# A change to a kernel

A Trainium2 kernel in raw Bass. Each change is traced through the code before it is run; then its result is given, and at the end why.

## The inputs

From the reference program:

~~~python
D_MODEL = 1024
BATCH = 1
SEQ = 512
DEPTH = 2
CHUNK = 64
HEAD_DIM = 64
ROT_DIM = HEAD_DIM // 4
ROPE_THETA = 500000.0
N_HEADS_A = 6
N_HEADS_B = 5
N_HEADS_C = 5
WIDTH_A = N_HEADS_A * HEAD_DIM
WIDTH_B = N_HEADS_B * HEAD_DIM
WIDTH_C = N_HEADS_C * HEAD_DIM
MIX_WIDTH = WIDTH_A + WIDTH_B + WIDTH_C
IDX_HEADS = 8
IDX_DIM = 64
TOPK_MAX = 256
PREV_CHUNKS = 8
BAND = (PREV_CHUNKS + 1) * CHUNK
REL_CLIP = 128
Q_BLOCK = 128
N_BRANCH = 3
FFN_HIDDEN = -(-8 * D_MODEL // (3 * 256)) * 256
RMS_EPS = 1e-6
FORGET_BIAS_LO = 2.0
FORGET_BIAS_HI = 6.0
SPLIT_SIZES = (WIDTH_A, WIDTH_A, WIDTH_A, IDX_HEADS * IDX_DIM, IDX_DIM, IDX_HEADS,
               3 * WIDTH_B, 3 * WIDTH_C, N_HEADS_C, N_BRANCH * D_MODEL)
IN_WIDTH = sum(SPLIT_SIZES)
CTX_LEN = 256
GRID_W = 64
POOL_WIDTH = 512
POOL_WINDOWS = (2, 4, 8, 16)
POOL_GROUPS = len(POOL_WINDOWS)
POOL_GC = POOL_WIDTH // POOL_GROUPS
N_HEADS = 4
V_DIM = 2 * HEAD_DIM
QK_WIDTH = N_HEADS * 2 * HEAD_DIM
ROPE_BASE = 10000.0
def setup_inputs(seed=0):
    out = dict(first_inputs(seed))
    for name, value in second_inputs(seed + 1).items():
        if name != "x":
            out[name + "_2"] = value
    return out
def setup_inputs(seed=0):
    import zlib
    import numpy as np
    out = dict(_drawn_inputs(seed))
    spreads = {}
    factors = {'ada_b': 3.679,
     'norm1_g': 4.099,
     'rel_bias': 3.373,
     'g_mix_2': 7.047,
     'g_mlp_2': 3.836,
     'lam_q2_2': 5.216,
     'g_subln_2': 8.0}
    for name, (base, spread) in spreads.items():
        noise = np.random.default_rng([zlib.crc32(name.encode()), seed]).standard_normal(out[name].shape)
        drawn = base * np.exp(spread * noise) if base else spread * noise
        out[name] = __import__('jax').numpy.asarray(drawn.astype(out[name].dtype))
    for name, factor in factors.items():
        out[name] = (out[name] * factor).astype(out[name].dtype)
    return out
~~~

## The kernel

This version passes the check below. Parts that the changes do not touch are left out, as marked.

~~~python
from contextlib import ExitStack, contextmanager
import numpy as np
import concourse.bass as bass
from concourse import mybir
from concourse.alu_op_type import AluOpType as ALU
F32 = mybir.dt.float32
F32R = mybir.dt.float32r
BF16 = mybir.dt.bfloat16
I32 = mybir.dt.int32
ACT = mybir.ActivationFunctionType
AX = mybir.AxisListType
P = 128
D = 1024
KT = D // P
T = 512
TT = T // P
TC = 256
TA = TC + T
HD = 64
CHUNK = 64
EPS = 1e-6
NEG = -1.0e30
TAKEN = -3.0e38
TOPK = min(256, T // 4)
HA, HB, HC, HI = 6, 5, 5, 8
WA, WB, WC = HA * HD, HB * HD, HC * HD
OQA, OKA, OVA = 0, WA, 2 * WA
OQI = 3 * WA
OKI = OQI + HI * HD
OWI = OKI + HD
OB = OWI + HI
OC = OB + 3 * WB
OF = OC + 3 * WC
OG = OF + HC
INW = OG + 3 * D
FFN = -(-8 * D // 768) * 256
TILES = ([OQA + P * i for i in range(6)] + [OQI + P * i for i in range(4)] + [OKI]
# ... lines 38 to 40 left out
REL = 128
NH2 = 4
POOLW = 512
WINDOWS = (2, 4, 8, 16)
INW2 = 2048
DFF = 4 * D
DEPTH = 2
PAD = 8
UPAD = TA + 4 * PAD
REL_ROW = 512
SLOT = 9 * 2 * P
CREDIT = 4096
class Progress:
    def __init__(self, nc, sem, engine=None, step=1):
        self.sem, self.step, self.steps = sem, step, 0
        self.count = CREDIT
        (engine or nc.sync).sem_inc(sem, self.count)
    def after(self, instruction):
        instruction.then_inc(self.sem, self.step)
        self.builder.waiting.pop(id(self.engine), None)
        self.count = self.count + self.step
        self.steps += self.step
        return (self, self.count, self.steps)
class Buffer:
    def __init__(self, writer):
        self.writer, self.last = writer, []
class Builder:
    def __init__(self, nc, plan):
        self.nc, self.plan, self.n_loops = nc, plan, 0
        self.ctx = ExitStack()
        self.marks = []
        self.counters, self.seen, self.waiting = [], {}, {}
        self.pe = self.counter("pe_done", nc.tensor)
        self.act = self.counter("act_done", nc.scalar)
        self.dve = self.counter("dve_done", nc.vector)
        self.pool = self.counter("pool_done", nc.gpsimd)
        self.held = self.ctx.enter_context(nc.semaphore("held"))
    def counter(self, name, engine=None, step=1):
        c = Progress(self.nc, self.ctx.enter_context(self.nc.semaphore(name)), engine, step)
        c.engine, c.builder = engine, self
        self.counters.append(c)
        return c
    def wait(self, engine, *tokens):
        for token in tokens:
            if token is None:
                continue
            if isinstance(token, list):
                self.wait(engine, *token)
                continue
            counter, count, steps = token
            key = (id(engine), id(counter))
            if steps is not None and key in self.seen and self.seen[key] >= steps:
                continue
            waiting = self.waiting.setdefault(id(engine), set())
            if not isinstance(count, int) and id(counter) in waiting:
                self.hold(engine)
                waiting.clear()
            engine.wait_ge(counter.sem, count)
            waiting.add(id(counter))
            if not isinstance(count, int) and engine not in (self.nc.tensor, self.nc.scalar):
                self.hold(engine)
                waiting.clear()
            if steps is not None:
                self.seen[key] = steps
    def mark(self, name):
        self.marks.append((name, self.nc.next_id()))
    def hold(self, engine):
        engine.sem_inc(self.held, 1)
    def acquire(self, buffer):
        self.wait(buffer.writer, *buffer.last)
    @contextmanager
    def loop(self, trips, buffers, engines=None):
        key = self.n_loops
        self.n_loops += 1
        plan = self.plan.get(key, {})
        start = [(c, c.count, c.steps) for c in self.counters]
        at = {id(c): n for n, (c, _, _) in enumerate(start)}
        delta = plan.get("delta", [0] * len(start))
        ends = plan.get("ends", [None] * len(buffers))
        for b, end in zip(buffers, ends):
            met = {at_end: c.steps + off - delta[at_end] for at_end, off in end or [] for c in [self.counters[at_end]]}
            if not plan or not all(at[id(c)] in met and steps <= met[at[id(c)]] for c, _, steps in b.last):
                self.acquire(b)
        if engines is None:
            self.hold(self.nc.tensor)
        before = [b.last for b in buffers]
        seen = dict(self.seen)
        kw = {} if engines is None else {"engines": engines}
        with self.nc.Fori(0, trips, **kw) as i:
            self.seen = {}
            for (c, count, _), d in zip(start, delta):
                if d:
                    c.count = count + i * d
            carried = []
            for b, end in zip(buffers, ends):
                if end is not None:
                    b.last = [(start[n][0], start[n][1] + i * delta[n] + (off - delta[n]), start[n][2] + off - delta[n])
                              for n, off in end]
                else:
                    b.last = list(b.last)
                carried.append(b.last)
            yield i
            found = [c.steps - s for c, _, s in start]
            now = []
            for b, was in zip(buffers, carried):
                now.append(None if b.last is was else
                           [(at[id(c)], steps - start[at[id(c)]][2]) for c, _, steps in b.last])
            self.plan[key] = {"delta": found, "ends": now}
        for (c, count, steps), d in zip(start, found):
            c.count = count + trips * d
            c.steps = steps + trips * d
        for b, end, was in zip(buffers, now, before):
            b.last = was if end is None else [
                (start[n][0], start[n][1] + (trips - 1) * found[n] + off,
                 start[n][2] + (trips - 1) * found[n] + off) for n, off in end]
        self.seen = seen
def dyn(ap, index):
    if isinstance(index, int):
        return ap[:, index]
    got = ap[:, bass.ds(index, 1)]
    if len(got.shape) == 3:
        return got.rearrange("p a n -> p (a n)")
    return got
def program(nc, plan, a, n_first=2, n_second=2):
    b = Builder(nc, plan)
    tensor, vector, scalar, gpsimd, sync = nc.tensor, nc.vector, nc.scalar, nc.gpsimd, nc.sync
    pe, act, dve, pool = b.pe, b.act, b.dve, b.pool
    names = {}
    def sb(scope, name, shape, dt=F32):
        names[name] = names.get(name, 0) + 1
        if names[name] > 1:
            name = f"{name}_{names[name]}"
        return scope.enter_context(nc.sbuf_tensor(name, shape, dt))
    top = b.ctx
    X = sb(top, "x", [P, KT, TA])
    raw = sb(top, "raw_weights", [P, 2, SLOT])
    whi = sb(top, "weights_hi", [P, 2, SLOT], F32R)
    wlo = sb(top, "weights_lo", [P, 2, SLOT], F32R)
    cst = sb(top, "constants", [P, 6, P])
    ident, perm, meanm, dup, dupperm, sel = (cst[:, n, :] for n in range(6))
    identb = sb(top, "identity_bf16", [P, P], BF16)
    causal = sb(top, "causal_bf16", [P, P], BF16)
    eps = sb(top, "eps", [P, 1])
    cond = sb(top, "cond", [P, KT, 32])
    mod = sb(top, "mod", [P, 48, 3])
    ada_bias = sb(top, "ada_bias", [P, 48])
    ada_rows = sb(top, "ada_rows", [P, 2, 256])
    col = sb(top, "norm_columns", [P, 2, KT, 3])
    small = sb(top, "small", [P, 16, 4])
    psum = top.enter_context(nc.psum_tensor("psum", [P, 8 * 512], F32))
    bank = [psum[:, 512 * n:512 * n + 512] for n in range(8)]
    bank_use = [Buffer(tensor) for _ in range(8)]
    arrived = [b.counter(f"weights_arrived{r}", step=16) for r in range(2)]
    loaded = [b.counter(f"small_load{n}", step=16) for n in range(8)]
    loads = [0]
    raw_use = [Buffer(sync), Buffer(sync)]
    split_use = [Buffer(gpsimd), Buffer(gpsimd)]
    ring, split_ring = [0], [0]
    def load(dst, src):
        loads[0] += 1
        return loaded[loads[0] % 8].after(scalar.dma_start(dst, src))
    def fetch(kt, cols, pieces):
        r = ring[0] % 2
        ring[0] += 1
        view = raw[:, r, 0:kt * cols].rearrange("p (k n) -> p k n", k=kt)
        b.acquire(raw_use[r])
        for ks, cs, rows, src in pieces:
            token = arrived[r].after(sync.dma_start(view[0:rows, ks, cs], src))
        return r, view, token
    def weights(kt, cols, pieces):
        from_, _, token = fetch(kt, cols, pieces)
        n = kt * cols
        r = split_ring[0] % 2
        split_ring[0] += 1
        b.acquire(split_use[r])
        b.wait(gpsimd, token)
        hi_done = pool.after(gpsimd.tensor_scalar(whi[:, r, 0:n], raw[:, from_, 0:n], 1.0, 1.0, ALU.mult, ALU.mult))
        b.wait(gpsimd, hi_done)
        done = pool.after(gpsimd.tensor_tensor(wlo[:, r, 0:n], raw[:, from_, 0:n], whi[:, r, 0:n].bitcast(F32),
                                               ALU.subtract))
        raw_use[from_].last = [done]
        hi = whi[:, r, 0:n].rearrange("p (k n) -> p k n", k=kt)
        lo = wlo[:, r, 0:n].rearrange("p (k n) -> p k n", k=kt)
        return r, hi, lo, done
    def rows_of(w, l, r0, kt, c0, cols):
        if l is None:
            v = w[r0:r0 + kt * P] if isinstance(r0, int) else w[bass.ds(r0, kt * P)]
        else:
            v = w[bass.ds(l, 1)].rearrange("l r c -> (l r) c") if not isinstance(l, int) else w[l]
            v = v[r0:r0 + kt * P] if isinstance(r0, int) else v[bass.ds(r0, kt * P)]
        v = v.rearrange("(k p) c -> p k c", p=P)
        return v[:, :, c0:c0 + cols] if isinstance(c0, int) else v[:, :, bass.ds(c0, cols)]
    def matrix(w, l, c0, cols, kt=KT, r0=0):
        return weights(kt, cols, [(slice(0, kt), slice(0, cols), P, rows_of(w, l, r0, kt, c0, cols))])
    def product(out, stationary, moving, first, last):
        (sh, sl), (mh, ml) = stationary, moving
        tensor.matmul(out, sh, mh, start=first, stop=False)
        tensor.matmul(out, sh, ml, start=False, stop=False)
        return tensor.matmul(out, sl, mh, start=False, stop=last)
# ... lines 240 to 242 left out
    t_const = load(cst[:], a["consts"])
    t_x = load(X[:, :, TC:TA], a["x_t"].rearrange("(k p) t -> p k t", p=P))
    t_ctx = load(X[:, :, 0:TC], a["ctx_t"].rearrange("(k p) t -> p k t", p=P))
    with ExitStack() as s:
        cm = sb(s, "causal_f32", [P, P])
        t_cm = load(cm[:], a["causal"])
# ... lines 249 to 255 left out
    START = t_init
    def all_done(*engines):
        for e in engines:
            for c in (pe, act, dve):
                if c.steps:
                    b.wait(e, (c, c.count, c.steps))
    def condition(sources):
        with ExitStack() as s:
            cin = sb(s, "cond_in", [P, 3, KT])
            sg = sb(s, "cond_sigmoid", [P, 3, KT])
            all_done(scalar, vector)
            t = [load(cin[:, m, :], src) for m, src in enumerate(sources)]
            z = dve.after(vector.memset(cond[:], 0.0))
            m = len(sources)
            b.wait(scalar, t)
            t = act.after(scalar.activation(sg[:, 0:m, :], cin[:, 0:m, :], ACT.Sigmoid))
            b.wait(vector, t, z)
            for n in range(m):
                dve.after(vector.tensor_tensor(cond[:, :, n], cin[:, n, :], sg[:, n, :], ALU.mult))
            all_done(scalar, tensor)
    def ada_first():
        with ExitStack() as s:
            rows = sb(s, "ada_rows", [P, 2, 512])
            m = 3
            row_use = Buffer(scalar)
            row_use.last = [(dve, dve.count, dve.steps)]
            t_b = load(ada_bias[:], a["ada_b_cols"][0])
            b.wait(vector, t_b)
            with b.loop(2, [*raw_use, *bank_use[0:4], row_use]) as i:
                for half in range(2):
                    b.acquire(bank_use[half])
# ... lines 287 to 316 left out
                    if half == 1:
                        row_use.last = [t_cols]
            all_done(vector, scalar, tensor)
    def ada_steps(slots, row_banks, col_bank):
        n = len(slots)
        calls = iter(range(n + 2))
        row_use = [Buffer(scalar), Buffer(scalar)]
        t_rows, t_copy = {}, {}
        def step():
            c = next(calls, None)
            if c is None:
                return
            if 1 <= c <= n:
                q = (c - 1) % 2
                bk = row_banks[(c - 1) % len(row_banks)]
                b.wait(scalar, t_rows[c - 1])
                b.acquire(row_use[q])
# ... lines 334 to 379 left out
    def ada_slots(layer, j0, j1):
        return [(layer + j // 24, j % 24) for j in range(j0, j1)]
    def load_bias(layer, with_next):
        all_done(scalar)
        for l_, c0, c1 in ((layer, 16, 48), (layer + 1, 0, 16))[0:1 + with_next]:
            src = a["ada_b_cols"][l_] if isinstance(l_, int) else \
                a["ada_b_cols"][bass.ds(l_, 1)].rearrange("l p n -> (l p) n")
            b.wait(vector, load(ada_bias[:, c0:c1], src[:, c0:c1]))
    def norm_scales(g, sc, sh, m):
        b.wait(vector, (dve, dve.count, dve.steps))
        t = dve.after(vector.scalar_tensor_tensor(out=col[:, 0, :, m], in0=mod[:, sc * 8:sc * 8 + 8, m], scalar=1.0,
                                                  in1=g, op0=ALU.add, op1=ALU.mult))
        t = dve.after(vector.tensor_copy(col[:, 1, :, m], mod[:, sh * 8:sh * 8 + 8, m]))
        return t
# ... lines 394 to 407 left out
    def inverse_root(t, x0, x1, tmp, bk):
        rstd = tmp["rstd"][:, 0:x1 - x0]
        b.wait(scalar, t)
        b.acquire(tmp["rstd_use"])
        t = act.after(scalar.activation(rstd, bank[bk][:, 0:x1 - x0], ACT.Sqrt, bias=eps[:, 0:1]))
        bank_use[bk].last = [t]
        b.wait(vector, t)
        t = dve.after(vector.reciprocal(rstd, rstd))
        b.wait(vector, t)
        return rstd
    def norm_buffers(s):
        return {"rstd": sb(s, "rstd", [P, 512]), "work": sb(s, "norm_work", [P, 4, 512]),
                "sq_use": [Buffer(scalar), Buffer(scalar)], "rstd_use": Buffer(scalar)}
    h_ready = {}
    def norm(segments, hh, hl, ada_parts):
        with ExitStack() as s:
            tmp = norm_buffers(s)
            scaled = tmp["work"]
            use = [Buffer(vector) for _ in range(4)]
            all_done(scalar, vector, tensor)
            for seg, (x0, x1, h0, m) in enumerate(segments):
                n = x1 - x0
                step = ada_steps(ada_parts[seg], (0, 1), 2)
                step()
                step()
                t = squares(x0, x1, tmp, 7 - seg)
                step()
                rstd = inverse_root(t, x0, x1, tmp, 7 - seg)
                for u_ in use:
                    u_.last = [t]
                th = {}
                for k in range(KT + 1):
                    if k < KT:
                        u = scaled[:, k % 4, 0:n]
                        b.acquire(use[k % 4])
                        t = dve.after(vector.scalar_tensor_tensor(out=u, in0=X[:, k, x0:x1], scalar=col[:, 0, k, m:m + 1],
                                                                  in1=rstd, op0=ALU.mult, op1=ALU.mult))
                        tmp["rstd_use"].last = [t]
                        b.wait(scalar, t)
                        th[k] = act.after(scalar.activation(hh[:, k, h0:h0 + n], u, ACT.Identity, bias=col[:, 1, k, m:m + 1]))
                    step()
                    if k:
                        k -= 1
                        b.wait(vector, th[k])
                        t = dve.after(vector.scalar_tensor_tensor(
                            out=hl[:, k, h0:h0 + n], in0=scaled[:, k % 4, 0:n], scalar=col[:, 1, k, m:m + 1],
                            in1=hh[:, k, h0:h0 + n].bitcast(F32), op0=ALU.add, op1=ALU.subtract))
                        use[k % 4].last = [t]
                        h_ready[k] = t
                for q in range(2):
                    tmp["sq_use"][q].last = [t]
                step.finish()
            all_done(scalar, vector)
    def split_out(hi, lo, value, token):
        b.wait(scalar, token)
        t = act.after(scalar.copy(hi, value))
        b.wait(vector, t, token)
        return dve.after(vector.tensor_tensor(lo, value, hi.bitcast(F32), ALU.subtract))
    def transposed(slot, c, h, chunks, banks, k_rows=None):
        r, hi, lo, ready = slot
        b.wait(tensor, ready)
        for (c0, c1), bk in zip(chunks, banks):
            b.acquire(bank_use[bk])
            kt = hi.shape[1]
            for k in range(kt):
                n = P if k_rows is None else k_rows[k]
                xh, xl = h(k)
                if k in h_ready:
                    b.wait(tensor, h_ready.pop(k))
                ins = product(bank[bk][:, 0:c1 - c0], (hi[0:n, k, c:c + P], lo[0:n, k, c:c + P]),
                              (xh[0:n, c0:c1], xl[0:n, c0:c1]), k == 0, k == kt - 1)
# ... lines 479 to 481 left out
    def natural(slot, c, n, h, tok0, bk):
        r, hi, lo, ready = slot
        b.wait(tensor, ready)
        b.acquire(bank_use[bk])
        for k in range(KT):
            xh, xl = h(k)
            ins = product(bank[bk][:, 0:n], (xh[:, tok0:tok0 + P], xl[:, tok0:tok0 + P]),
                          (hi[:, k, c:c + n], lo[:, k, c:c + n]), k == 0, k == KT - 1)
        t = pe.after(ins)
        split_use[r].last = [t]
        return t
    ALLBUF = [*raw_use, *split_use, *bank_use]
# ... lines 494 to 501 left out
    def h1(k):
        return hh[:, k, :], hl[:, k, :]
# ... lines 504 to 511 left out
            def step(ins):
                t = dve.after(ins)
                b.wait(vector, t)
                return t
# ... lines 516 to 535 left out
    def rope_sines(t):
        b.wait(scalar, t)
        for x in (ropec, ropes):
            t = act.after(scalar.activation(x[:], x[:], ACT.Sin))
        b.wait(vector, t)
        dve.after(vector.tensor_scalar(ropes[:], ropes[:], small[:, 0, 1:2], None, ALU.mult))
# ... lines 542 to 552 left out
        tmp_use.last = [t3]
        return t3
    def first_layer(l):
# ... lines 556 to 680 left out
        def select():
            for i in range(3):
                b.acquire(chain[i])
                dve.after(vector.tensor_scalar(maska[:, i + 1, 0:(i + 2) * P], work[:, i, 0:(i + 2) * P],
                                               -2.9e38, NEG, ALU.is_gt, ALU.mult))
            t = dve.after(vector.memset(maska[:, 0, 0:P], 0.0))
            b.wait(vector, t)
            t = dve.after(vector.memset(maska[0:CHUNK, 0, CHUNK:P], NEG))
            b.wait(vector, t)
# ... lines 690 to 755 left out
        def attend(n_heads, tile0, kind, t_qk, t_v):
            units = [(h, i) for h in range(n_heads) for i in range(TT)]
            st = {}
            def load_diagonals(h):
                b.acquire(relt_use)
                src = a["rel"]
                st["d", h] = load(relt[:], bass.AP(src.tensor, l * (HB * REL_ROW) + h * REL_ROW, [[1, P], [1, 384]]))
# ... lines 763 to 866 left out
            def take_out(u):
                h, i = units[u]
                w = (i + 1) * P
                q = u % 2
                bk = 2 + q
                b.wait(scalar, st["p", u])
                b.acquire(probt_use[q])
                t = act.after(scalar.copy(probt[:, q, 0:w], bank[bk][:, 0:w]))
                bank_use[bk].last = [t]
                st["t", u] = t
            def values(u):
# ... lines 878 to 881 left out
                b.wait(tensor, st["t", u])
                if h % 2 == 0 and i == 0:
                    b.acquire(bank_use[ob])
                for j in range(i + 1):
# ... lines 886 to 888 left out
                probt_use[q].last = [t]
                if i == TT - 1 and (h % 2 == 1 or h == n_heads - 1):
                    n = p0 + HD
                    tile = tile0 + h // 2
# ... lines 893 to 897 left out
            scores(0)
            for u in range(len(units) + 2):
                if u == 2:
                    b.wait(tensor, *t_v)
                if u + 1 < len(units):
                    scores(u + 1)
                if u < len(units):
                    maximum(u)
                    exponential(u)
                if 1 <= u <= len(units):
                    normalise(u - 1)
                    take_out(u - 1)
                if u >= 2:
                    values(u - 2)
                if step and u % 5 in (1, 3):
                    step()
            if step:
# ... lines 915 to 934 left out
        def forget_columns():
            b.wait(tensor, *f_sum)
            b.acquire(bank_use[7])
            for n in range(TT):
                ins = tensor.matmul(bank[7][:, n * HC:n * HC + HC], F[:, n * P:n * P + P], ident[0:HC, 0:HC],
                                    start=n == 0, stop=n == TT - 1, skip_group_check=True)
            t = pe.after(ins)
            b.wait(vector, t)
            t = dve.after(vector.tensor_copy(fcol[:].rearrange("p n h -> p (n h)"), bank[7][:, 0:TT * HC]))
            bank_use[7].last = [t]
            b.wait(scalar, t)
        b.mark("projA")
        ada_a = ada_steps(ada_slots(l, 12, 16), (4,), 7)
        b.wait(scalar, *scored)
        tokens = project(0, OQA, OKA, OVA, HA, TA0, True)
        b.mark("attA")
        attend(HA, 0, "A", *tokens)
        b.mark("projB")
        tokens = project(1, OB, OB + WB, OB + 2 * WB, HB, TB0, False)
        b.mark("attB")
        attend(HB, 3, "B", *tokens)
        b.mark("projC")
        tokens = project(2, OC, OC + WC, OC + 2 * WC, HC, TC0, False, extra=P)
        b.mark("attC")
        attend(HC, 6, "C", *tokens)
        all_done(tensor, vector, scalar)
        att.close()
        b.mark("mix1")
        ys = ExitStack()
        yh = sb(ys, "y_hi", [P, KT, T], F32R)
        yl = sb(ys, "y_lo", [P, KT, T], F32R)
        all_done(tensor, vector, scalar)
        with ExitStack() as s:
            gate = sb(s, "gates", [P, 6, T])
            gate_use = [Buffer(scalar) for _ in range(6)]
            acc = gate
            branch_rows = [P, P, P, P, P, HD, P, P, HD]
            branch_start = [0, P, 2 * P, WA, WA + P, WA + 2 * P, WA + WB, WA + WB + P, WA + WB + 2 * P]
            y_use = Buffer(scalar)
            with b.loop(KT // 2, [*ALLBUF, *gate_use]) as jj:
                for br in range(3):
                    slot = matrix(wi, l, OG + br * D + jj * 256, 256)
# ... lines 977 to 987 left out
                pieces = [(slice(n, n + 1), slice(0, 256), rows,
                           wb[r0:r0 + rows, cs].rearrange("(k p) c -> p k c", k=1))
                          for n, (r0, rows) in enumerate(zip(branch_start, branch_rows))]
                slot = weights(9, 256, pieces)
                r, hi, lo, ready = slot
                b.wait(tensor, ready)
                for q in range(2):
                    tb = []
                    for br in range(3):
                        bk = 2 + 3 * q + br
                        b.acquire(bank_use[bk])
                        for n in range(3):
                            k = 3 * br + n
                            rows = branch_rows[k]
                            ins = product(bank[bk][:, :], (hi[0:rows, k, q * P:q * P + P], lo[0:rows, k, q * P:q * P + P]),
                                          (oh[0:rows, k, :], ol[0:rows, k, :]), n == 0, n == 2)
                        tb.append(pe.after(ins))
                    split_use[r].last = [tb[-1]]
                    ts = []
                    for br in range(3):
                        b.wait(vector, tb[br], (act, act.count, act.steps))
                        g = gate[:, 2 * br + q, :]
                        t = dve.after(vector.tensor_tensor(g, bank[2 + 3 * q + br][:, :], g, ALU.mult))
                        bank_use[2 + 3 * q + br].last = [t]
                        ts.append(t)
                    b.wait(vector, *ts)
                    t = dve.after(vector.tensor_tensor(gate[:, q, :], gate[:, q, :], gate[:, 2 + q, :], ALU.add))
                    b.wait(vector, t)
                    t = dve.after(vector.tensor_tensor(gate[:, q, :], gate[:, q, :], gate[:, 4 + q, :], ALU.add))
                    t = split_out(dyn(yh, jj * 2 + q), dyn(yl, jj * 2 + q), gate[:, q, :], t)
                    for n in (q, 2 + q, 4 + q):
                        gate_use[n].last = [t]
            all_done(tensor, vector, scalar)
        b.mark("out1")
        residual(a["w_out"], l, lambda k: (yh[:, k, :], yl[:, k, :]), KT, 0, [(TC, TA, 0, 2, 0)])
        ys.close()
        mix.close()
        b.mark("norm1b")
        norm_scales(pcol[:, KT:2 * KT], 4, 3, 0)
        norm([(TC, TA, 0, 0)], hh, hl, [ada_slots(l, 28, 32)])
        with ExitStack() as s:
            h_ready.clear()
            uh = sb(s, "hidden_hi", [P, 8, T], F32R)
            ul = sb(s, "hidden_lo", [P, 8, T], F32R)
            b.mark("ffn1")
            sg = sb(s, "silu", [P, 2, T])
            sg_use = [Buffer(scalar), Buffer(scalar)]
            hid_use = Buffer(scalar)
            wf = a["w_ffn_in"]
            all_done(tensor, vector, scalar)
            for t0, nt in ((0, 8), (8, 8), (16, 6)):
                b.wait(scalar, (pe, pe.count, pe.steps))
                b.wait(vector, (pe, pe.count, pe.steps))
                with b.loop(nt // 2, [*ALLBUF, *sg_use]) as i:
                    for q in range(2):
                        c0 = (i * 2 + (t0 + q)) * P
                        slot = weights(KT, 256, [(slice(0, KT), slice(0, P), P, rows_of(wf, l, 0, KT, c0, P)),
                                                 (slice(0, KT), slice(P, 2 * P), P, rows_of(wf, l, 0, KT, c0 + FFN, P))])
                        bg_, bu_ = 2 * q, 2 * q + 1
                        tg = transposed(slot, 0, h1, [(0, T)], [bg_])
                        tu = transposed(slot, P, h1, [(0, T)], [bu_])
                        b.wait(scalar, tg)
                        b.acquire(sg_use[q])
                        t = act.after(scalar.activation(sg[:, q, :], bank[bg_][:, :], ACT.Sigmoid))
                        b.wait(vector, t, tg)
                        t = dve.after(vector.tensor_tensor(sg[:, q, :], bank[bg_][:, :], sg[:, q, :], ALU.mult))
                        bank_use[bg_].last = [t]
                        b.wait(vector, t, tu)
                        t = dve.after(vector.tensor_tensor(sg[:, q, :], bank[bu_][:, :], sg[:, q, :], ALU.mult))
                        bank_use[bu_].last = [t]
                        t = split_out(dyn(uh, i * 2 + q), dyn(ul, i * 2 + q), sg[:, q, :], t)
                        sg_use[q].last = [t]
                residual(a["w_ffn_out"], l, lambda k: (uh[:, k, :], ul[:, k, :]), nt, t0 * P, [(TC, TA, 0, 5, 0)])
            all_done(tensor, vector, scalar)
    def residual(w, l, h, kt, r0, segments):
        b.wait(tensor, (dve, dve.count, dve.steps), (act, act.count, act.steps))
        n_seg = len(segments)
        with b.loop(2, ALLBUF) as i:
            for q in range(2):
                slot = matrix(w, l, i * 512 + q * 256, 256, kt=kt, r0=r0)
                for c in range(2):
                    tile = i * 4 + 2 * q + c
                    banks = [(2 * q + c) * n_seg + n for n in range(n_seg)]
                    t = transposed(slot, c * P, h, [(h0, h0 + x1 - x0) for x0, x1, _, _, h0 in segments], banks)
                    b.wait(vector, t)
                    for bk, (x0, x1, m, part, _) in zip(banks, segments):
                        xs = dynx(tile, x0, x1)
                        g = mod[:, bass.ds(part * 8 + tile, 1), m]
                        t = dve.after(vector.scalar_tensor_tensor(out=xs, in0=bank[bk][:, 0:x1 - x0], scalar=g, in1=xs,
                                                                  op0=ALU.mult, op1=ALU.add))
                        bank_use[bk].last = [t]
    def dynx(tile, x0, x1):
        return X[:, bass.ds(tile, 1), x0:x1].rearrange("p a n -> p (a n)")
    def scale_norm(g):
        with ExitStack() as s:
            tmp = norm_buffers(s)
            gf = sb(s, "norm_g", [P, KT])
            all_done(vector, scalar, tensor)
            t_g = load(gf[:], g)
            rstd = inverse_root(squares(TC, TA, tmp, 7), TC, TA, tmp, 7)
            b.wait(vector, t_g)
            for k in range(KT):
                dve.after(vector.scalar_tensor_tensor(out=X[:, k, TC:TA], in0=X[:, k, TC:TA], scalar=gf[:, k:k + 1],
                                                      in1=rstd, op0=ALU.mult, op1=ALU.mult))
            all_done(vector, scalar, tensor)
    negsel = sb(first, "minus_row_select", [P, HC, P])
    t_ns = load(negsel[0:HC], a["negsel"])
    b.wait(tensor, t_ns)
    condition([a["c_cols"], a["c2_cols"], a["cctx_cols"]])
    b.mark("ada")
    t_angles = rope_tables()
    ada_first()
    rope_sines(t_angles)
    if n_first:
        with b.loop(n_first, ALLBUF) as l:
            first_layer(l)
    first.close()
    scale_norm(a["final1_cols"])
    second = ExitStack()
    gh = sb(second, "h2_hi", [P, KT, TA], F32R)
    gl = sb(second, "h2_lo", [P, KT, TA], F32R)
    cos2 = sb(second, "axial_cos", [P, T])
    sin2 = sb(second, "axial_sin", [P, T])
# ... lines 1111 to 1116 left out
    def h2(k):
        return gh[:, k, :], gl[:, k, :]
    CTX, TOK = (0, TC), (TC, TA)
    def second_layer(L, last):
        lam0 = 0.8 - 0.6 * float(np.exp(-0.3 * L))
        all_done(vector, scalar, tensor)
        t_c = load(pcol2[:], a["cols2"][L])
        t_l = load(lamr[:], a["lam"][L:L + 1].to_broadcast((P, 4, HD)))
        b.wait(vector, t_c, t_l)
        b.wait(scalar, t_c, t_l)
        load_bias(DEPTH + L, not last)
        for n in range(2):
            t = dve.after(vector.tensor_tensor(lamr[:, 2 * n, :], lamr[:, 2 * n, :], lamr[:, 2 * n + 1, :], ALU.mult))
# ... lines 1130 to 1139 left out
        for m in (1, 2):
            norm_scales(pcol2[:, 0:KT], 1, 0, m)
        norm([(0, TC, 0, 2), (TC, TA, TC, 1)], gh, gl, [ada_slots(DEPTH + L, 8, 14), ada_slots(DEPTH + L, 14, 20)])
        att = ExitStack()
        b.mark("proj2")
        q_t = sb(att, "q2", [P, NH2, TA])
        k_t = sb(att, "k2", [P, NH2, TA])
        v_n = sb(att, "v2", [P, TA // P, NH2 * P])
        u_t = sb(att, "pool_in", [P, NH2, UPAD])
        prob = sb(att, "maps", [P, 2, 2 * TA])
        probt = sb(att, "map_t", [P, 2, TA])
        tmp = prob[:, 0, 0:T]
        tmp_use = Buffer(vector)
        w = a["w_in_2"]
        all_done(vector, scalar, tensor)
        t_z = dve.after(vector.memset(u_t[:], 0.0))
        b.wait(scalar, t_z)
        segs = [TOK] if last else [CTX, TOK]
        for part, dst in ((0, u_t), (1, q_t), (2, k_t)):
            chunks = [CTX, TOK] if part == 2 else segs
            for half in range(2):
                slot = matrix(w, L, 512 * part + 256 * half, 256)
                for c in range(2):
                    n = 2 * half + c
                    banks = [2 * (n % 2) + i for i in range(len(chunks))]
                    t = transposed(slot, c * P, h2, chunks, banks)
                    b.wait(scalar, t)
# ... lines 1167 to 1174 left out
                    if part:
                        b.wait(vector, t)
                        rope(t, dst[:, n, TC:TA], cos2[:], sin2[:], tmp, tmp_use, 4 + n % 2, perm2[:])
        s_a, s_b = prob[:, 0, 0:UPAD], prob[:, 1, 0:UPAD]
        wp = ada_rows[:].rearrange("p a n -> p (a n)").rearrange("p (g d) -> p g d", g=4)
# ... lines 1180 to 1202 left out
        def pool_out(g, c0, c1):
            o = PAD if c0 == 0 else 3 * PAD
            b.acquire(bank_use[6])
            y = bank[6][:, 0:c1 - c0]
            t = pe.after(tensor.matmul(y, wp[:, g, :], u_t[:, g, o + c0:o + c1], start=True, stop=True))
            b.wait(scalar, t)
            scale = pcol2[:, 2 * KT + g:2 * KT + g + 1]
            t = act.after(scalar.activation(gh[:, g, c0:c1], y, ACT.Copy, scale=scale))
            b.wait(vector, t)
            t = dve.after(vector.scalar_tensor_tensor(out=gl[:, g, c0:c1], in0=y, scalar=scale,
                                                      in1=gh[:, g, c0:c1].bitcast(F32), op0=ALU.mult, op1=ALU.subtract))
            bank_use[6].last = [t]
        for half in range(2):
            slot = matrix(w, L, 1536 + 256 * half, 256)
            for n in range(TA // P):
                t = natural(slot, 0, 256, h2, n * P, n % 4)
                b.wait(scalar, t)
                t = act.after(scalar.copy(v_n[:, n, 256 * half:256 * half + 256], bank[n % 4][:, 0:256]))
                bank_use[n % 4].last = [t]
            for g in (2 * half, 2 * half + 1):
                centred_mean(g)
        all_done(vector, scalar, tensor)
        t_w = load(wp, a["w_pool_2"][L].rearrange("g c d -> c g d"))
        b.mark("att2")
        head = u_t[:, 2:4, 0:T]
        prob_use = [Buffer(scalar), Buffer(scalar)]
        probt_use = [Buffer(scalar), Buffer(scalar)]
        pair_use = [Buffer(tensor), Buffer(tensor)]
        units = []
        for n in range(NH2):
            if not last:
                units += [(n, t, TC, 0) for t in range(2)]
            units += [(n, t, TA, 1) for t in range(2, TA // P)]
        st, ended, head_use = {}, [], Buffer(scalar)
        def scores(u):
            n, t, nk, _ = units[u]
# ... lines 1239 to 1245 left out
            for m, c0, c1 in cuts:
                if (m, c0, nk) == (1, 0, TA):
                    b.wait(tensor, shared)
                at = o + m * max(nk, 512) + c0
                ins = tensor.matmul(psum[:, at:at + c1 - c0], q_t[HD * m:HD * m + HD, n, t * P:t * P + P],
                                    k_t[HD * m:HD * m + HD, n, c0:c1], start=True, stop=True)
                if (m, c0) == (0, 512):
                    shared = pe.after(ins)
            st["s", u] = pe.after(ins)
        def maximum(u):
            n, t, nk, _ = units[u]
            o = (u % 2) * 3 * 512
            b.wait(vector, st["s", u])
            st["m", u] = dve.after(vector.tensor_reduce(
                stat2[:, u % 4, 0:2], psum[:, o:o + 2 * max(nk, 512)].rearrange("p (m k) -> p m k", m=2)[:, :, 0:nk],
                AX.X, ALU.max, negate=True))
        def exponential(u):
            n, t, nk, _ = units[u]
            q = u % 2
            o = q * 3 * 512
            nm, rs = stat2[:, u % 4, 0:2], stat2[:, u % 4, 2:4]
            b.wait(scalar, st["m", u])
            b.acquire(prob_use[q])
            for m in range(2):
                tk = act.after(scalar.activation(prob[:, q, m * nk:m * nk + nk], psum[:, o + m * max(nk, 512):o + m * max(nk, 512) + nk],
                                                 ACT.Exp, bias=nm[:, m:m + 1], accum_out=rs[:, m:m + 1]))
            pair_use[q].last = [tk]
            st["e", u] = tk
        def combine(u):
            n, t, nk, _ = units[u]
            q = u % 2
            rs, rr = stat2[:, u % 4, 2:4], stat2[:, u % 4, 4:6]
            e0, e1 = prob[:, q, 0:nk], prob[:, q, nk:2 * nk]
            b.wait(vector, st["e", u])
            tk = dve.after(vector.reciprocal(rr, rs))
            b.wait(vector, tk)
            tk = dve.after(vector.tensor_scalar(e1, e1, rr[:, 1:2], lams[:, 5:6], ALU.mult, ALU.mult))
            b.wait(vector, tk)
            st["c", u] = dve.after(vector.scalar_tensor_tensor(out=e0, in0=e0, scalar=rr[:, 0:1], in1=e1,
                                                               op0=ALU.mult, op1=ALU.add))
# ... lines 1286 to 1298 left out
        def take_out(u, j0):
            n, t, nk, _ = units[u]
            q = u % 2
            j1 = min(j0 + 4, nk // P)
            if j0 >= j1:
                return
            b.wait(scalar, st["p", u])
            if j0 == 0:
                b.acquire(probt_use[q])
            tk = act.after(scalar.copy(probt[:, q, j0 * P:j1 * P], bank[6][:, 0:(j1 - j0) * P]))
            bank_use[6].last = [tk]
            st["t", u] = tk
        def values(u):
# ... lines 1312 to 1321 left out
            probt_use[q].last = [tk]
            if t == TA // P - 1 or (not is_tok and t == 1):
                w_ = T if is_tok else TC
                b.wait(scalar, tk)
                b.acquire(head_use)
# ... lines 1327 to 1329 left out
                t_q = act.after(scalar.activation(head[:, 1, 0:w_], head[:, 0, 0:w_], ACT.Square))
                ended.append((n, w_, TC if is_tok else 0, t_q))
        def head_norm():
            n, w_, c0, t_q = ended.pop(0)
# ... lines 1334 to 1346 left out
        scores(0)
        for u in range(len(units) + 3):
            if u + 1 < len(units):
                scores(u + 1)
            if u < len(units):
                maximum(u)
                exponential(u)
            if 1 <= u <= len(units):
                combine(u - 1)
                turn(u - 1, 0)
                take_out(u - 1, 0)
            ending = list(ended)
            if 2 <= u <= len(units) + 1:
                values(u - 2)
            if 1 <= u <= len(units):
                turn(u - 1, 4)
                take_out(u - 1, 4)
            if ending:
                head_norm()
            for g in {0: (2,), 1: (3,), 3: (0,), 5: (1,)}.get(u, ()):
                b.wait(tensor, t_w)
                for c0, c1 in segs:
                    pool_out(g, c0, c1)
        all_done(vector, scalar, tensor)
        att.close()
        out_segs = [(TC, TA, 1, 2, TC)] if last else [(0, TC, 2, 2, 0), (TC, TA, 1, 2, TC)]
        b.mark("out2")
        residual(a["w_out_2"], L, h2, KT, 0, out_segs)
        b.mark("norm2b")
        for m in (1, 2):
            norm_scales(pcol2[:, KT:2 * KT], 4, 3, m)
        if last:
            norm([(TC, TA, TC, 1)], gh, gl, [ada_slots(DEPTH + L, 20, 24)])
        else:
            norm([(0, TC, 0, 2), (TC, TA, TC, 1)], gh, gl,
                 [ada_slots(DEPTH + L, 20, 26), ada_slots(DEPTH + L, 26, 32)])
        with ExitStack() as s:
            h_ready.clear()
            uh = sb(s, "hidden2_hi", [P, 8, TA], F32R)
            ul = sb(s, "hidden2_lo", [P, 8, TA], F32R)
            b.mark("mlp2")
            sq = sb(s, "relu_squared", [P, 2, T])
            sq_use = [Buffer(scalar), Buffer(scalar)]
            hid_use = Buffer(scalar)
            all_done(vector, scalar, tensor)
            with b.loop(DFF // D, [*ALLBUF, *sq_use, hid_use]) as chunk:
                b.acquire(hid_use)
                with b.loop(2, [*ALLBUF, *sq_use]) as i:
                    for q in range(2):
                        slot = matrix(a["w_mlp1_2"], L, chunk * D + i * 512 + q * 256, 256)
                        for c in range(2):
                            banks = [(2 * q + c) * len(segs) + n for n in range(len(segs))]
                            t = transposed(slot, c * P, h2, segs, banks)
                            for bk, (c0, c1) in zip(banks, segs):
                                sb_ = bk % 2
                                y = sq[:, sb_, 0:c1 - c0]
                                b.wait(scalar, t)
                                b.acquire(sq_use[sb_])
                                tk = act.after(scalar.activation(y, bank[bk][:, 0:c1 - c0], ACT.Relu))
                                bank_use[bk].last = [tk]
                                b.wait(vector, tk)
                                tk = dve.after(vector.tensor_tensor(y, y, y, ALU.mult))
                                dst = i * 4 + (2 * q + c)
                                tk = split_out(uh[:, bass.ds(dst, 1), c0:c1].rearrange("p a n -> p (a n)"),
                                               ul[:, bass.ds(dst, 1), c0:c1].rearrange("p a n -> p (a n)"), y, tk)
                                sq_use[sb_].last = [tk]
                out_segs = [(x0, x1, m, 5, h0) for x0, x1, m, _, h0 in out_segs]
                residual(a["w_mlp2_2"], L, lambda k: (uh[:, k, :], ul[:, k, :]), KT, chunk * D, out_segs)
                hid_use.last = [(pe, pe.count, pe.steps)]
            all_done(vector, scalar, tensor)
    load_t = [load(cos2[:], a["cos2"]), load(sin2[:], a["sin2"]), load(perm2[:], a["perm2"]), load(edge[:], a["edge"])]
    b.wait(vector, *load_t)
    b.wait(tensor, *load_t)
    for L in range(n_second):
        second_layer(L, L == DEPTH - 1)
    second.close()
    scale_norm(a["g_final_cols"])
    out = a["out"].rearrange("(k p) t -> k p t", p=P)
    stores = b.counter("stores", step=16)
    all_done(sync)
    for k in range(KT):
        t_out = stores.after(sync.dma_start(out[k], X[:, k, TC:TA]))
    b.wait(sync, t_out)
    return b
def columns(v):
    v = np.asarray(v)
    v = v.reshape(v.shape[:-1] + (v.shape[-1] // P, P))
    return np.ascontiguousarray(np.swapaxes(v, -1, -2))
def swap_matrix(half, span):
    m = np.zeros((P, P), np.float32)
    for r in range(P):
        d = r % HD
        if d < span:
            m[r, r + half if d % (2 * half) < half else r - half] = 1.0
    return m
def constants():
    ident = np.eye(P, dtype=np.float32)
    swap = swap_matrix(8, 16)
    dup = np.zeros((P, P), np.float32)
    dup[np.arange(P) % HD, np.arange(P)] = 1.0
    sel = np.zeros((P, P), np.float32)
    for g in range(4):
        sel[32 * g, 0] = sel[32 * g + 1, 1] = sel[32 * g + 2, 2] = 1.0
    consts = np.stack([ident, swap, np.full((P, P), 1.0 / D, np.float32), dup, dup @ swap, sel], 1)
# ... lines 1451 to 1463 left out
    edge = np.ones((P, 4, 16), np.float32)
    for g, w in enumerate(WINDOWS):
        for e in range(8):
            edge[:, g, e] = w / min(w, e + w // 2)
# ... lines 1468 to 1472 left out
def lay_out(i):
    i = {k: np.asarray(v) for k, v in i.items()}
    b_in = i["b_in"]
    tiles = np.stack([b_in[:, o:o + P] for o in TILES], -1)
# ... lines 1477 to 1479 left out
    a = {
# ... lines 1481 to 1484 left out
        "w_in": i["w_in"], "b_in": b_in, "rel": rel, "w_branch": i["w_branch"], "w_out": i["w_out"],
        "final1_cols": columns(i["final_g"]), "w_ffn_in": i["w_ffn_in"], "w_ffn_out": i["w_ffn_out"], "g_final_cols": columns(i["g_final_2"]),
    }
    a.update({
        "c2_cols": columns(i["c_2"][0]), "cctx_cols": columns(i["c_ctx_2"]),
        "cols2": np.concatenate([columns(i["g_mix_2"]), columns(i["g_mlp_2"]), columns(i["s_pool_2"]),
                                 columns(i["g_subln_2"])], -1),
        "lam": np.stack([i["lam_q1_2"], i["lam_k1_2"], i["lam_q2_2"], i["lam_k2_2"]], 1),
        "w_in_2": i["w_in_2"], "w_pool_2": i["w_pool_2"], "w_out_2": i["w_out_2"],
        "w_mlp1_2": i["w_mlp1_2"], "w_mlp2_2": i["w_mlp2_2"],
    })
    a.update(constants())
    return {k: np.ascontiguousarray(v) for k, v in a.items()}
def kernel(**inputs):
    import concourse.bacc as bacc
    from concourse.bass_utils import run_bass_kernel_spmd
    arrays = lay_out(inputs)
    def build(plan):
        nc = bacc.Bacc("TRN2", target_bir_lowering=False, num_devices=1)
        a = {n: nc.dram_tensor(f"in_{n}", v.shape, mybir.dt.from_np(v.dtype), kind="ExternalInput").ap()
             for n, v in arrays.items()}
        a["out"] = nc.dram_tensor("out_t", (D, T), F32, kind="ExternalOutput").ap()
        with program(nc, plan, a).ctx:
            pass
        return nc
    plan = {}
    build(plan)
    nc = build(plan)
    r = run_bass_kernel_spmd(nc, [{f"in_{n}": v for n, v in arrays.items()}], core_ids=[0])
    return np.ascontiguousarray(r.results[0]["out_t"].T)[None]
~~~

## The check

Each version is built for the chip and then run in the instruction-level simulator with its race detector on. The run must end, and the outputs must be finite and agree with the reference within bounds. A version can fail by a data race, a semaphore race, a deadlock, NaN or inf, wrong values, a read of memory that it has not written, or a refusal by the build. The simulator fills memory that was never written with NaN and refuses most reads of bytes that still belong to an earlier tile.

## Change 1, to the kernel above

~~~diff
--- before.py
+++ after.py
@@ -117,9 +117,13 @@
         at = {id(c): n for n, (c, _, _) in enumerate(start)}
         delta = plan.get("delta", [0] * len(start))
         ends = plan.get("ends", [None] * len(buffers))
+        earlier = {}
         for b, end in zip(buffers, ends):
-            met = {at_end: c.steps + off - delta[at_end] for at_end, off in end or [] for c in [self.counters[at_end]]}
-            if not plan or not all(at[id(c)] in met and steps <= met[at[id(c)]] for c, _, steps in b.last):
+            met = {n: start[n][2] + off - delta[n] for n, off in end or []}
+            open_ = [t for t in b.last if at[id(t[0])] not in met or t[2] is None or t[2] > met[at[id(t[0])]]]
+            if b.writer is self.nc.tensor and plan and end and not any(at[id(t[0])] in met for t in open_):
+                earlier[id(b)] = before_loop(open_)
+            elif not plan or open_:
                 self.acquire(b)
         if engines is None:
             self.hold(self.nc.tensor)
@@ -135,7 +139,7 @@
             for b, end in zip(buffers, ends):
                 if end is not None:
                     b.last = [(start[n][0], start[n][1] + i * delta[n] + (off - delta[n]), start[n][2] + off - delta[n])
-                              for n, off in end]
+                              for n, off in end] + earlier.get(id(b), [])
                 else:
                     b.last = list(b.last)
                 carried.append(b.last)
@@ -154,6 +158,8 @@
                 (start[n][0], start[n][1] + (trips - 1) * found[n] + off,
                  start[n][2] + (trips - 1) * found[n] + off) for n, off in end]
         self.seen = seen
+def before_loop(tokens):
+    return [(c, count, None) for c, count, _ in tokens]
 def dyn(ap, index):
     if isinstance(index, int):
         return ap[:, index]
@@ -1026,19 +1032,19 @@
         norm_scales(pcol[:, KT:2 * KT], 4, 3, 0)
         norm([(TC, TA, 0, 0)], hh, hl, [ada_slots(l, 28, 32)])
         with ExitStack() as s:
-            h_ready.clear()
             uh = sb(s, "hidden_hi", [P, 8, T], F32R)
             ul = sb(s, "hidden_lo", [P, 8, T], F32R)
             b.mark("ffn1")
             sg = sb(s, "silu", [P, 2, T])
             sg_use = [Buffer(scalar), Buffer(scalar)]
-            hid_use = Buffer(scalar)
+            hid = [Buffer(tensor), Buffer(tensor)]
             wf = a["w_ffn_in"]
-            all_done(tensor, vector, scalar)
+            all_done(vector, scalar)
+            h_ready.update({k: before_loop([t]) for k, t in h_ready.items()})
             for t0, nt in ((0, 8), (8, 8), (16, 6)):
                 b.wait(scalar, (pe, pe.count, pe.steps))
                 b.wait(vector, (pe, pe.count, pe.steps))
-                with b.loop(nt // 2, [*ALLBUF, *sg_use]) as i:
+                with b.loop(nt // 2, [*ALLBUF, *sg_use, *hid]) as i:
                     for q in range(2):
                         c0 = (i * 2 + (t0 + q)) * P
                         slot = weights(KT, 256, [(slice(0, KT), slice(0, P), P, rows_of(wf, l, 0, KT, c0, P)),
@@ -1056,13 +1062,17 @@
                         t = dve.after(vector.tensor_tensor(sg[:, q, :], bank[bu_][:, :], sg[:, q, :], ALU.mult))
                         bank_use[bu_].last = [t]
                         t = split_out(dyn(uh, i * 2 + q), dyn(ul, i * 2 + q), sg[:, q, :], t)
-                        sg_use[q].last = [t]
-                residual(a["w_ffn_out"], l, lambda k: (uh[:, k, :], ul[:, k, :]), nt, t0 * P, [(TC, TA, 0, 5, 0)])
+                        sg_use[q].last = hid[q].last = [t]
+                residual(a["w_ffn_out"], l, lambda k: (uh[:, k, :], ul[:, k, :]), nt, t0 * P, [(TC, TA, 0, 5, 0)],
+                         [h_.last for h_ in hid])
             all_done(tensor, vector, scalar)
-    def residual(w, l, h, kt, r0, segments):
-        b.wait(tensor, (dve, dve.count, dve.steps), (act, act.count, act.steps))
+    def residual(w, l, h, kt, r0, segments, ready=None):
+        if ready is None:
+            b.wait(tensor, (dve, dve.count, dve.steps), (act, act.count, act.steps))
         n_seg = len(segments)
         with b.loop(2, ALLBUF) as i:
+            if ready is not None:
+                h_ready.update({kt - len(ready) + n: before_loop(t) for n, t in enumerate(ready)})
             for q in range(2):
                 slot = matrix(w, l, i * 512 + q * 256, 256, kt=kt, r0=r0)
                 for c in range(2):
@@ -1381,17 +1391,18 @@
             norm([(0, TC, 0, 2), (TC, TA, TC, 1)], gh, gl,
                  [ada_slots(DEPTH + L, 20, 26), ada_slots(DEPTH + L, 26, 32)])
         with ExitStack() as s:
-            h_ready.clear()
             uh = sb(s, "hidden2_hi", [P, 8, TA], F32R)
             ul = sb(s, "hidden2_lo", [P, 8, TA], F32R)
             b.mark("mlp2")
             sq = sb(s, "relu_squared", [P, 2, T])
             sq_use = [Buffer(scalar), Buffer(scalar)]
             hid_use = Buffer(scalar)
-            all_done(vector, scalar, tensor)
-            with b.loop(DFF // D, [*ALLBUF, *sq_use, hid_use]) as chunk:
+            hid = [Buffer(tensor) for _ in range(4)]
+            all_done(vector, scalar)
+            h_ready.update({k: before_loop([t]) for k, t in h_ready.items()})
+            with b.loop(DFF // D, [*ALLBUF, *sq_use, *hid, hid_use]) as chunk:
                 b.acquire(hid_use)
-                with b.loop(2, [*ALLBUF, *sq_use]) as i:
+                with b.loop(2, [*ALLBUF, *sq_use, *hid]) as i:
                     for q in range(2):
                         slot = matrix(a["w_mlp1_2"], L, chunk * D + i * 512 + q * 256, 256)
                         for c in range(2):
@@ -1410,8 +1421,10 @@
                                 tk = split_out(uh[:, bass.ds(dst, 1), c0:c1].rearrange("p a n -> p (a n)"),
                                                ul[:, bass.ds(dst, 1), c0:c1].rearrange("p a n -> p (a n)"), y, tk)
                                 sq_use[sb_].last = [tk]
+                            hid[2 * q + c].last = [tk]
                 out_segs = [(x0, x1, m, 5, h0) for x0, x1, m, _, h0 in out_segs]
-                residual(a["w_mlp2_2"], L, lambda k: (uh[:, k, :], ul[:, k, :]), KT, chunk * D, out_segs)
+                residual(a["w_mlp2_2"], L, lambda k: (uh[:, k, :], ul[:, k, :]), KT, chunk * D, out_segs,
+                         [h_.last for h_ in hid])
                 hid_use.last = [(pe, pe.count, pe.steps)]
             all_done(vector, scalar, tensor)
     load_t = [load(cos2[:], a["cos2"]), load(sin2[:], a["sin2"]), load(perm2[:], a["perm2"]), load(edge[:], a["edge"])]
~~~

### Trace

1. The hunks, in order.
 - `loop` entry: `met` is rebuilt from `start`. Tensor-written buffers (banks, `hid`) whose open tokens are on counters absent from `met` go to `earlier` instead of being acquired before the loop.
 - `carried`: the `earlier` tokens are appended to `b.last`.
 - `before_loop`: makes tokens with steps `None`.
 - ffn1: `h_ready.clear()` and tensor's `all_done` go. `h_ready` is rewritten as lists, `hid[0:2]` are added, and `residual` gets their tokens.
 - `residual`: the full wait on dve and act is skipped when `ready` is given. `h_ready[kt-len+n]` is set in the loop body.
 - mlp2: the same with four `hid` buffers and nested loops.

2. Loop entry for ordinary buffers. The old test acquired unless every token satisfied `steps <= met`. The new `open_` collects exactly the tokens that fail it, plus any with `None`. For sync, gpsimd, scalar and vector writers the result is unchanged. `start[n][2]` equals the old `c.steps`, since `start` was taken just before.

3. Do `None` steps break other code? `wait` guards both uses with `steps is not None`, so the wait is emitted and nothing enters `seen`. `now` computes `steps - start[...]` only when `b.last is was` is false, meaning a writer replaced the list. Replacements are `[t]` from `after`, the `(pe, pe.count, pe.steps)` of `hid_use`, or the loop-exit list built with numeric steps. On exit with `end is None`, the `before` object returns, so the outer identity test still holds. A nested loop that meets a `None` token treats it as open by `t[2] is None`. No arithmetic reaches a `None`.

4. Is a deferred bank still waited on before its first write? It has an `end`, so the body sets its `last`. `transposed`, `natural` and the mix loop call `b.acquire(bank_use[bk])` before their matmuls, and that list now holds carried plus earlier tokens. The wait repeats on later trips with an old count, and the counters only grow. The first-layer `scores`, `squares` and part of `project` are left out, so their acquires cannot be checked here. The printed `norm` and mix paths also have `all_done(..., tensor)` ahead of them, which orders tensor behind all earlier act and dve work.

5. ffn1, reading `hh` and `hl` without tensor's `all_done`. `norm` stores `h_ready[k] = t`, the dve subtract writing `hl[k]`, after `b.wait(vector, th[k])` on the act write of `hh[k]`. One token therefore covers both halves. All keys 0..7 are written, since k runs to KT and is then decremented. `transposed` pops each key at its first traced use: q=0, the gate product, inside the loop body. At run time trip 0 waits at each k, and trips 1..3 find the count already met. The up product and the second and third ffn loops follow on tensor's in-order matmuls, and `hh` is not rewritten. The count is an absolute value, possibly in the outer `l`, because `before_loop` copies it. This closes on the popped wait.

6. ffn1 `uh`/`ul` space. It may reuse `norm`'s work area. Its writers are act and dve, and `all_done(vector, scalar)` makes both wait for pe, act and dve. Tensor only reads it.

7. ffn1 `residual`, nt=8. `hid` gives keys 6 and 7, while tiles 0..5 have no own wait. What orders k=0 to 5? Per q, dve steps three times: gate multiply, up multiply, lo subtract; a trip is six. Call the dve count at residual entry S. Tile 7's subtract is S, its multiplies S-2 and S-1; tile 6's subtract is S-3. Before the loop, bank 0's last is S-5. In the residual loop delta is 4 and bank 0's off is 1, so met is S-3 and the token is closed. Is the wait lost, then? The carried token on trip 0 is start+1-4 = S-3, and `transposed` acquires it before k=0. That covers every subtract of tiles 0..6, each behind its act copy through `b.wait(vector, t, token)`. The VectorE queue is strict FIFO in the Trainium skill's PSUM page, and the increments sit on the instructions, so the count names completed predecessors. Tile 7 waits on `hid[1].last`, which is S. The other banks are 1: S-4 against S-2; 2: S-2 against S-1; 3: S-1 against S. All are closed, and carried counts at least as large are waited on.

8. ffn1, last group nt=6: kt=6, keys 4 and 5; the last trip i=2 writes 4 and 5. Bank 0's S-3 covers tiles 0..4. The keys are popped by the six-step k loop, so none leaks into the next norm. Rewriting `uh` in the next group follows `b.wait(scalar, (pe, ...))` and the vector twin, so the write-after-read is ordered.

9. mlp2 entry. With two segments, the second overwrites `h_ready[k]` with a later dve count, which also covers the first segment. The pops fall inside the inner loop of chunk 0's traced body, and later chunks meet the old count. `hid_use` is still acquired by scalar, with the pe token of the previous residual. The first write of each tile is act's copy and the subtract waits for that copy, so both halves follow the previous chunk's reads.

10. mlp2 `residual`, last layer (one segment). Banks 0..3 end the inner loop with act tokens from the Relu, while residual's ends are on dve. Act is not in `met`, so those tokens are deferred into the body. Suspicion: does ul[3] of i=0 have an order before the read at k=3? Bank 0's Relu at i=1 acquires `sq_use[0]`, tile 2's subtract, which leaves tile 3's subtract out. The carried dve token closes this: bank 0 waits start+1-4 = S-3. Each mlp tile takes two dve steps, so S-3 is tile 6's square; tiles 0..5 are finished. Keys 4..7 wait on their own subtracts, and i=1 writes tiles 4..7 as dst = 4+2q+c.

11. mlp2 `residual`, two segments. Delta is 8, so bank 0 waits S-7; a tile takes four steps, and S-7 is tile 6's first. Tiles 0..5 are covered. The `hid[2q+c]` tokens are set after the segment loop, so they cover both segments of tiles 6 and 7. The deferred Relu token still guards the PSUM overwrite of each bank.

12. mlp1 banks at chunk c≥1. Outer ends are dve tokens of the previous residual. Entering the inner loop, whose ends are act, those of banks 2 and 3 are deferred and kept in `b.last` with counts in `chunk`; banks 0 and 1 also hold the norm's act token, whose counter is in `met`, so they are acquired before the inner loop. For chunk 0 the count is start+off-delta, which dve's work before the loop reaches. Tensor thus waits for residual's dve read before overwriting the bank.

13. Repeated waits on one semaphore. `wait` inserts a `hold` on tensor when a register-valued count follows an unconsumed wait on the same counter. In the second layer `wait` inserts no hold before a constant `h_ready` count. Each that `wait` emits is its own `wait_ge` call, and no printed line merges two. All are thresholds on growing counters, whose producers precede the wait in program order and do not depend on it, so no cycle appears.

14. First build: with an empty plan, `not plan` still acquires everything and `hid` begins with empty lists; the second build carries the deferral. `hid` buffers are never acquired inside a loop and serve only as token records. No new operand, tile or shape reaches an engine.

15. Weighing. The riskiest new access is tensor's read of `ul[:, 3, ...]` in the last layer's `residual`, where neither a `hid` token nor the Relu token covers it; the carried count start+off-delta on bank 0, S-3, closes it. What remains is the unseen bank handling and the mixed waits, neither of which shows a fault in the printed lines. The forecast is a pass.

Verdict before the run: it passes the check (chance of passing: 84 in 100).

### Result

The version passed the check.

## Why change 1 passed

A near version failed with a data race:

~~~text
PsumBankConflict: PSUM bank conflict (core 0): PE WRITE(psum) and the earlier DVE READ(psum) both use PSUM bank 1, partitions 0-31, and nothing orders them: the earlier instruction is DVE instruction #588 and engine PE is only synchronized with DVE instructions through #587.
Prior Instruction I-7937 : DVE TensorTensor out=[dt.float32@silu_set:[[1024, 128], [1, 512]]] in=[dt.float32@psum_set+512:[[4096, 128], [1, 512]], dt.float32@silu_set:[[1024, 128], [1, 512]]] op=AluOpType.mult  update:S[dve_done]++1
[cut]
~~~

From that version to this one:

~~~diff
--- before.py
+++ after.py
@@ -121,7 +121,7 @@
         for b, end in zip(buffers, ends):
             met = {n: start[n][2] + off - delta[n] for n, off in end or []}
-            open_ = [t for t in b.last if at[id(t[0])] not in met or t[2] > met[at[id(t[0])]]]
+            open_ = [t for t in b.last if at[id(t[0])] not in met or t[2] is None or t[2] > met[at[id(t[0])]]]
             if b.writer is self.nc.tensor and plan and end and not any(at[id(t[0])] in met for t in open_):
-                earlier[id(b)] = open_
+                earlier[id(b)] = before_loop(open_)
             elif not plan or open_:
                 self.acquire(b)
@@ -159,4 +159,6 @@
                  start[n][2] + (trips - 1) * found[n] + off) for n, off in end]
         self.seen = seen
+def before_loop(tokens):
+    return [(c, count, None) for c, count, _ in tokens]
 def dyn(ap, index):
     if isinstance(index, int):
@@ -1039,4 +1041,5 @@
             wf = a["w_ffn_in"]
             all_done(vector, scalar)
+            h_ready.update({k: before_loop([t]) for k, t in h_ready.items()})
             for t0, nt in ((0, 8), (8, 8), (16, 6)):
                 b.wait(scalar, (pe, pe.count, pe.steps))
@@ -1070,5 +1073,5 @@
         with b.loop(2, ALLBUF) as i:
             if ready is not None:
-                h_ready.update({kt - len(ready) + n: t for n, t in enumerate(ready)})
+                h_ready.update({kt - len(ready) + n: before_loop(t) for n, t in enumerate(ready)})
             for q in range(2):
                 slot = matrix(w, l, i * 512 + q * 256, 256, kt=kt, r0=r0)
@@ -1397,4 +1400,5 @@
             hid = [Buffer(tensor) for _ in range(4)]
             all_done(vector, scalar)
+            h_ready.update({k: before_loop([t]) for k, t in h_ready.items()})
             with b.loop(DFF // D, [*ALLBUF, *sq_use, *hid, hid_use]) as chunk:
                 b.acquire(hid_use)
~~~

`wait` skips a token when `self.seen[key] >= steps`. In a loop that comparison holds for every trip only if the recorded token's count grows at least as fast per trip as the skipped token's. This rule comes from the code.

In the near version, ffn1's `h_ready` tokens kept numeric steps. During the gate product they raise `seen` for tensor on dve, to about the loop's start. Bank 1's carried token has steps start+2-6 = start-4, so its wait before the up product was dropped. On trip 0 that is harmless. Its real count, however, grows by 6 a trip while the constant count does not.

From trip 1, tensor is therefore ordered only by bank 0's token, the gate multiply. The message fits: PE is synchronized through #587, and #588 is the `silu` multiply reading `psum_set+512`, bank 1. That #587 is the gate multiply is likely. The PE instruction is cut, but after that read the next PE write of bank 1 is either in the ffn1 loop's next trip or in the residual. The residual is excluded: bank 0 there waits for S-3, the subtract after that read.

Here `before_loop` returns `(c, count, None)`, and `if steps is not None:` keeps such a wait out of `seen`. `h_ready.update({k: before_loop([t]) for k, t in h_ready.items()})` applies it, so bank 1's own wait is emitted.

On a chip. No chip run of this version is shown, and a pass in the simulator leaves that open.

The trace in hindsight. The decisive fact is in step 3, "nothing enters `seen`", but only as a check that `None` breaks nothing. No step asks what a constant token with numeric steps would hide on later trips. Step 15 therefore names the wrong riskiest place: `ul[:, 3, ...]` is safely covered by S-3, whereas the near run broke at bank 1.

Step 14 is false in "`hid` buffers are never acquired inside a loop": in the first, discarded build, `elif not plan or open_` acquires their non-empty lists at the second and third ffn1 loop entries, inside the layer loop. Recounting S-3, S-7 and deltas 4, 6 and 8 agrees.

Step 4 left unseen acquires open. The simulator pass reports no fault from those or from step 13's mixed waits.

To carry over. When a wait on a token from before a loop is moved into the loop body, check whether recording it in the builder's `seen` table suppresses carried waits whose counts grow with the trip.
